# A change to a kernel

A Trainium2 kernel in raw Bass. Each change is traced through the code before it is run; then its result is given, and at the end why.

## The inputs

From the reference program:

~~~python
D_MODEL = 1024
BATCH = 1
SEQ = 2048
DEPTH = 1
HEAD_DIM = 64
MIX_WIDTH = D_MODEL
FOX_HEADS = (MIX_WIDTH // 2) // HEAD_DIM
SWA_Q_HEADS = (MIX_WIDTH // 2) // HEAD_DIM
SWA_KV_HEADS = 2
SWA_GROUP = SWA_Q_HEADS // SWA_KV_HEADS
WINDOW = 128
Q_BLOCK = 128
ROPE_THETA = 10000.0
RMS_EPS = 1e-6
FOX_W = FOX_HEADS * HEAD_DIM
SWA_W = SWA_Q_HEADS * HEAD_DIM
SWA_KV_W = SWA_KV_HEADS * HEAD_DIM
IN_SIZES = (FOX_W, FOX_W, FOX_W, FOX_HEADS, FOX_W, SWA_W, SWA_KV_W, SWA_KV_W, SWA_W)
IN_WIDTH = FOX_W * 4 + FOX_HEADS + SWA_W * 2 + SWA_KV_W * 2
N_META = 16
MIX_WIDTH_2 = D_MODEL
ATTN_WIDTH = MIX_WIDTH_2 // 2
HGRN_WIDTH = MIX_WIDTH_2 - ATTN_WIDTH
ATTN_HEADS = 8
ATTN_HEAD_DIM = ATTN_WIDTH // ATTN_HEADS
KV_RANK = 128
IDX_HEADS = 4
IDX_DIM = 64
TOPK_MAX = 256
HGRN_EXPAND = 128
HGRN_HEADS = HGRN_WIDTH // HGRN_EXPAND
HGRN_CHUNK = 64
REL_BUCKETS = 32
REL_MAX_DIST = 128
DN_ALPHA = (2 * DEPTH) ** 0.25
DN_BETA = (8 * DEPTH) ** -0.25
EPS = 1e-6
def setup_inputs(seed=0):
    out = dict(first_inputs(seed))
    for name, value in second_inputs(seed + 1).items():
        if name != "x":
            out[name + "_2"] = value
    return out
def setup_inputs(seed=0):
    import zlib
    import numpy as np
    out = dict(_drawn_inputs(seed))
    spreads = {}
    factors = {'sinks': 8.0,
     'meta_tokens_2': 6.66,
     'rel_bias_2': 8.0,
     'kv_norm_g_2': 8.0,
     'hgrn_norm_g_2': 2.851,
     'ln_b_2': 2.676}
    for name, (base, spread) in spreads.items():
        noise = np.random.default_rng([zlib.crc32(name.encode()), seed]).standard_normal(out[name].shape)
        drawn = base * np.exp(spread * noise) if base else spread * noise
        out[name] = __import__('jax').numpy.asarray(drawn.astype(out[name].dtype))
    for name, factor in factors.items():
        out[name] = (out[name] * factor).astype(out[name].dtype)
    return out
~~~

## The kernel

This version passes the check below. Parts that the changes do not touch are left out, as marked.

~~~python
import numpy as np
from contextlib import ExitStack
import concourse.bass as bass
from concourse import mybir
F32 = mybir.dt.float32
F32R = mybir.dt.float32r
BF16 = mybir.dt.bfloat16
I32 = mybir.dt.int32
ALU = mybir.AluOpType
ACT = mybir.ActivationFunctionType
AX = mybir.AxisListType
ds = bass.ds
P = 128
S = 2048
D = 1024
NT = S // P
DC = D // P
NMETA = 16
E = NMETA + S
# ... lines 20 to 22 left out
        self.eng, self.sem, self.at, self.lap, self.base = eng, sem, 0, 0, 0
    def up(self, ins):
        ins.then_inc(self.sem, 1)
        self.at += 1
        return ins
    def settle(self):
        self.eng.wait_ge(self.sem, self.lap + self.at)
    def enter(self, i, per):
        self.base, self.per, self.lap = self.at, per, i * per
    def leave(self, laps):
        assert self.at - self.base == self.per, (self.at - self.base, self.per)
        self.lap = 0
        self.at = self.base + self.per * laps
class Memory:
    def __init__(self, nc, own, used):
        self.nc, self.own, self.used = nc, own, used
    def sb(self, name, shape, dt=F32):
        return self.own.enter_context(self.nc.sbuf_tensor(name, shape, dt))
    def ps(self, name, shape, dt=F32):
        return self.own.enter_context(self.nc.psum_tensor(name, shape, dt))
    def sem(self, name):
        self.used.append(self.nc.alloc_semaphore(name=name))
        return self.used[-1]
# ... lines 46 to 51 left out
def stage_modulate(nc, used, x, c, w_ada, b_ada, g_pre, g_post, hT, gate_row, positions, inv_freq, turns):
    hT_hi, hT_lo = hT
    HALF = 12
# ... lines 55 to 66 left out
        ident = m.sb("identA", [P, P])
        ones = m.sb("onesA", [P, P])
# ... lines 69 to 75 left out
        pos, ang, turn, red = (m.sb(n, [P, 512]) for n in ("pos", "ang", "turn", "red"))
# ... lines 77 to 83 left out
        s_x = [m.sem(f"a_x_loaded{i}") for i in range(4)]
        s_const = m.sem("a_constants_made")
        s_sig = m.sem("a_sigmoid_of_c")
# ... lines 87 to 92 left out
        s_std = m.sem("a_root")
# ... lines 94 to 99 left out
        s_dve = m.sem("a_dve_own")
        s_gp = m.sem("a_pool_own")
# ... lines 102 to 282 left out
        self.products = self.full
RING = 4
# ... lines 285 to 287 left out
        self.before = before
    def tile(self):
        return self.i * self.pt + self.t0
# ... lines 291 to 298 left out
def stage_project(nc, used, tag, hT, w, jobs, forget=None):
# ... lines 300 to 309 left out
        if any(j.pieces is not None for j in jobs):
# ... lines 311 to 333 left out
        s_tick = m.sem(tag + "tick")
# ... lines 335 to 376 left out
            def load(job, n, pl):
                sp.wait_ge(s_split, pl.tile())
                if job.pieces is None:
                    sp.dma_start(w_raw[:, :, 0:job.width], wv[:, :, ds(n * job.width + job.first, job.width)]
                                 ).then_inc(s_raw, 16)
                else:
                    (a0, a1), *rest = job.pieces[n]
                    sp.dma_start(w_raw[:, :, 0:a1 - a0], wv[:, :, a0:a1]).then_inc(s_raw, 16)
                    if rest:
                        (b0, b1), = rest
                        sp.dma_start(w_raw[:, :, a1 - a0:a1 - a0 + b1 - b0], wv[:, :, b0:b1]).then_inc(s_rest, 16)
# ... lines 388 to 550 left out
H = 8
def make_masks(gp, own_, ident, mask_diag=None, mask_prev=None):
    own_.up(gp.memset(ident, 0.0))
    own_.settle()
    own_.up(gp.affine_select(out=ident, in_=ident, compare_op=ALU.not_equal, fill=1.0, base=0,
                             pattern=[[-1, P]], channel_multiplier=1))
# ... lines 557 to 569 left out
def stage_out(nc, used, tag, gated_T, part, gates, w_out, rows_in, rows_out, gate_row=None, ln=None):
# ... lines 571 to 573 left out
    with ExitStack() as own:
# ... lines 575 to 596 left out
        s_x = [m.sem(n_(f"rows_loaded{i}")) for i in range(2)]
        s_sig = m.sem(n_("sigmoid"))
# ... lines 599 to 602 left out
        s_ssq, s_var, s_std = m.sem(n_("ssq")), m.sem(n_("var")), m.sem(n_("root"))
        s_res = [m.sem(n_(f"result{i}")) for i in range(2)]
        s_st = [m.sem(n_(f"stored{i}")) for i in range(2)]
        s_dve = m.sem(n_("dve_own"))
# ... lines 607 to 750 left out
def stage_turn(nc, used, rows, meta, blocks, hT_meta, HT):
    NB = 4
    with ExitStack() as own:
        m = Memory(nc, own, used)
        ident = m.sb("identT", [P, P])
# ... lines 756 to 758 left out
        s_x = [m.sem(f"t_rows_loaded{j}") for j in range(NB)]
# ... lines 760 to 762 left out
        s_m, s_const, s_gp = m.sem("t_meta_loaded"), m.sem("t_identity"), m.sem("t_pool_own")
        s_st = m.sem("t_blocks_stored")
        s_mt, s_mh, s_ml = m.sem("t_meta_turned"), m.sem("t_meta_high"), m.sem("t_meta_low")
        block = own.enter_context(nc.Block())
        @block.sync
        def _(sp):
            sp.dma_start(mt[:], meta[:, :]).then_inc(s_m, 16)
            with sp.Fori(0, NT // NB) as i:
                for j in range(NB):
                    sp.wait_ge(s_tr[j], i)
                    sp.dma_start(xt[:, j, :], rows[ds(i * (NB * P) + j * P, P), :]).then_inc(s_x[j], 16)
        @block.gpsimd
        def _(gp):
            own_ = Tally(gp, s_gp)
            own_.up(gp.memset(ident[:], 0.0))
            own_.settle()
            gp.affine_select(out=ident[:], in_=ident[:], compare_op=ALU.not_equal, fill=1.0, base=0,
                             pattern=[[-1, P]], channel_multiplier=1).then_inc(s_const, 1)
            for b in range(2, NT // NB):
                for j in range(NB):
                    gp.wait_ge(s_lo[j], b + 1)
                for part in range(2):
                    gp.dma_start(HT[part, b - 2], blocks[part][b][:].bitcast(F32)).then_inc(s_st, 16)
            gp.wait_ge(s_st, 64)
        @block.tensor
        def _(pe):
            pe.wait_ge(s_const, 1)
            pe.wait_ge(s_m, 16)
            for k in range(DC):
                last = pe.transpose(pT[:, NB - 1, k * NMETA:(k + 1) * NMETA], mt[:, k * P:(k + 1) * P],
                                    ident[0:NMETA, 0:NMETA])
            last.then_inc(s_mt, 1)
            pe.wait_ge(s_ml, 1)
            with pe.Fori(0, NT // NB) as i:
                for j in range(NB):
                    pe.wait_ge(s_x[j], i * 16 + 16)
                    pe.wait_ge(s_lo[j], i)
                    for k in range(DC):
                        last = pe.transpose(pT[:, j, k * P:(k + 1) * P], xt[:, j, k * P:(k + 1) * P], ident[:])
                    last.then_inc(s_tr[j], 1)
        @block.scalar
        def _(act):
            act.wait_ge(s_mt, 1)
            act.activation(hT_meta[0][:], pT[:, NB - 1, 0:DC * NMETA].rearrange("p (k r) -> p k r", k=DC),
                           ACT.Copy).then_inc(s_mh, 1)
            for i in range(NT // NB):
                for j in range(NB):
                    act.wait_ge(s_tr[j], i + 1)
                    act.activation(blocks[0][i][:, :, j * P:(j + 1) * P],
                                   pT[:, j, :].rearrange("p (k r) -> p k r", k=DC), ACT.Copy).then_inc(s_hi, 1)
        @block.vector
        def _(v):
            v.wait_ge(s_mh, 1)
            v.tensor_tensor(hT_meta[1][:], pT[:, NB - 1, 0:DC * NMETA].rearrange("p (k r) -> p k r", k=DC),
                            hT_meta[0][:].bitcast(F32), ALU.subtract).then_inc(s_ml, 1)
            for i in range(NT // NB):
                for j in range(NB):
                    at = slice(j * P, (j + 1) * P)
                    v.wait_ge(s_hi, i * NB + j + 1)
                    v.tensor_tensor(blocks[1][i][:, :, at], pT[:, j, :].rearrange("p (k r) -> p k r", k=DC),
                                    blocks[0][i][:, :, at].bitcast(F32), ALU.subtract).then_inc(s_lo[j], 1)
# ... lines 824 to 993 stand in the diff
            v.wait_ge(s_c, 32)
            v.tensor_tensor(lp[:], lraw[:], lraw[:], ALU.subtract).then_inc(s_lb0, 1)
            v.wait_ge(s_lb1, 1)
            own_.up(v.reciprocal(linv[:], lexp[:]))
            own_.settle()
            own_.up(v.tensor_tensor(lp[:], lexp[:], linv[:], ALU.mult))
            own_.settle()
            own_.up(v.tensor_tensor(lb[:], lp[:], lp[:], ALU.subtract))
# ... lines 1002 to 1125 stand in the diff
RANK = 128
BUCKETS = 32
NE = NT + 1
BAND = P + 96 + NMETA
BACK = BAND - P - NMETA
PITCH = 368
def bucket_table():
    exact = BUCKETS // 2
    dist = np.maximum(P + BACK + NMETA - 1 - np.arange(PITCH), 0)
    large = exact + (np.log(np.maximum(dist, 1).astype(np.float32) / np.float32(exact)) / np.float32(np.log(128 / exact))
# ... lines 1136 to 1147 left out
def stage_lift(nc, used, CK, CKm, kv_norm_g, w_uk, w_uv, rel_bias, tables, KTs, VE, BVs, QT, QTs):
    with ExitStack() as own:
        m = Memory(nc, own, used)
        ident = m.sb("identL", [P, P])
        c, sq = m.sb("cL", [P, E]), m.sb("sqL", [P, E])
        scale = m.sb("scaleL", [P, 2, 512])
        g, eps = m.sb("gL", [P, 1]), m.sb("epsL", [P, 1])
# ... lines 1155 to 1157 left out
        cT = m.sb("cTL", [P, E])
        rb, ones, rbB = m.sb("rbL", [BUCKETS, H]), m.sb("onesL", [BUCKETS, P]), m.sb("rbBL", [BUCKETS, H, P])
# ... lines 1160 to 1168 left out
        s_in, s_const, s_gp, s_dve = (m.sem("l_" + n) for n in ("loaded", "constants", "pool_own", "dve_own"))
        s_bv, s_sq, s_ss, s_ln, s_std, s_cn = (m.sem("l_" + n) for n in (
            "bias_columns", "squares", "squares_summed", "log_mean_square", "inverse_root", "normalised"))
        s_tr, s_tc = m.sem("l_uk_turned"), m.sem("l_uk_copied")
        s_k, s_v, s_b = m.sem("l_keys"), m.sem("l_values"), m.sem("l_bias")
# ... lines 1174 to 1176 left out
        s_qh, s_ql = m.sem("l_queries_high"), m.sem("l_queries_low")
        s_kst, s_vst, s_bst = ([m.sem(f"l_{n}_stored{b}") for b in range(2)] for n in ("keys", "values", "bias"))
# ... lines 1179 to 1184 left out
        def _(sp):
# ... lines 1186 to 1215 left out
            for t in range(NE):
                rows, at = latent(t)
# ... lines 1218 to 1233 left out
        def _(v):
# ... lines 1235 to 1259 left out
            for t in range(NE):
                rows = latent(t)[0]
# ... lines 1262 to 1290 left out
        def _(pe):
# ... lines 1292 to 1315 left out
            for t in range(NE):
                rows, at = latent(t)
# ... lines 1318 to 1323 left out
NJ = S // QB4
# ... lines 1325 to 1329 left out
class Sweep:
# ... lines 1331 to 1361 left out
    def columns(self, h, j, kt):
        if self.heads[h].local:
            return max(0, kt - 4 * j) * P, min(QB4, (kt - 4 * j + 2) * P)
        return max(0, kt * P - self.meta - j * QB4), QB4
    def keys(self, j, kt):
# ... lines 1367 to 1378 left out
def stage_attend(nc, used, tag, heads, NB, rel=None, turns=None, sinks=None):
# ... lines 1380 to 1383 left out
    PVLAG, TAIL, SR, PR, MR = 2, 10, 3, 3, 6
    HALF = QB4 // 2
# ... lines 1386 to 1390 left out
    with ExitStack() as own:
        m = Memory(nc, own, used)
        n_ = lambda s: tag + s
        ident = m.sb(n_("ident"), [P, P])
# ... lines 1395 to 1413 left out
            bias = m.sb(n_("bias"), [P, 2, 3, BAND], F32R)
# ... lines 1415 to 1419 left out
            only = m.sb(n_("only"), [P, P])
        pM = m.ps(n_("pM"), [P, 2, QB4])
# ... lines 1422 to 1424 left out
        s_const = m.sem(n_("constants_made"))
        s_gp, s_dve = m.sem(n_("pool_own")), m.sem(n_("dve_own"))
# ... lines 1427 to 1430 left out
        s_v = [m.sem(n_(f"values_loaded{b}")) for b in range(NB)]
        s_z = [m.sem(n_(f"gates_loaded{b}")) for b in range(2)]
# ... lines 1433 to 1437 left out
        s_st = [m.sem(n_(f"output_stored{b}")) for b in range(2)]
# ... lines 1439 to 1489 left out
            def load_values(h):
                b = h % NB
                if h >= NB:
                    sp.wait_ge(s_pv, sw.head_unit0[h - NB + 1])
                if meta:
                    sp.dma_start(vv[0:NMETA, b, NT, 0:HD], heads[h].v[NT * P:E]).then_inc(s_v[b], 16)
                sp.dma_start(vv[:, b, 0:NT, 0:HD], heads[h].v[0:NT * P].rearrange("(t p) d -> p t d", p=P)
                             ).then_inc(s_v[b], 16)
# ... lines 1498 to 1879 left out
def stage_choose(nc, used, blocks, hT_meta, HT, w, strips, QI, KW, MK, MKT):
    CH = 512
    FREE = TOPK // P
    NQ = NT - FREE
# ... lines 1884 to 1886 left out
    RING, PER = 4, 6
# ... lines 1888 to 1890 left out
    products = [(n, q) for n, (z, s) in enumerate(tiles)
                for q in ([2 * z, 2 * z + 1] + ([4] if z == 0 and s.meta is not None else []))]
# ... lines 1893 to 1906 left out
    def group(i, kt):
        return range(kt, min(kt + 4, i + 2))
# ... lines 1909 to 1918 left out
        ident, causal = m.sb("identI", [P, P]), m.sb("causalI", [P, P])
# ... lines 1920 to 1923 left out
        key, bit, cand, low, mask = (m.sb(n + "I", [P, NQ], I32) for n in ("key", "bit", "cand", "low", "msk"))
        ones = m.sb("onesbI", [P, NQ], I32)
        T, bias, count, want, quota = (m.sb(n + "I", [P, NQ]) for n in ("T", "bias", "count", "want", "quota"))
# ... lines 1927 to 1934 left out
        eq, rank, one_row = shared[:, 0:2048], shared[:, 2048:4096], shared[:, 4096:5120].bitcast(BF16)
        turned = shared[:, 5120:6144].bitcast(BF16).rearrange("p (s a k) -> p s a k", s=4, a=4)
# ... lines 1937 to 1943 left out
        s_in, s_const, s_gp, s_dve, s_act = (m.sem("i_" + n) for n in (
            "weights_loaded", "constants", "pool_own", "dve_own", "act_own"))
# ... lines 1946 to 1950 left out
        s_mk, s_st = m.sem("i_mask"), m.sem("i_mask_stored")
        s_mt, s_mc = m.sem("i_mask_turned"), m.sem("i_mask_copied")
# ... lines 1953 to 2284 left out
def build_program(nc, x, c, positions, w_ada, b_ada, g_pre, w_in, b_fgate, sinks, w_out, g_post, meta_tokens,
# ... lines 2286 to 2289 left out
    def scratch(name, shape, dt=F32):
        return nc.dram_tensor("scratch_" + name, shape, dt, kind="Internal").ap()
    HALF = SCRATCH_ROW
    X1 = scratch("x1", (S, D))
    used = []
# ... lines 2295 to 2330 left out
    QH = scratch("qh", (HALF, S))
    FH, FHm = scratch("fh", (HALF, S)), scratch("fh_meta", (HALF, NMETA))
    IV, IVm = scratch("ih", (HALF, S)), scratch("ih_meta", (HALF, NMETA))
# ... lines 2334 to 2355 left out
        stage_choose(nc, used, [[pair[part] for pair in kept] for part in range(2)], hT_meta, HT, w_in_2, strips,
                     QI, KW, MK, MKT)
# ... lines 2358 to 2388 left out
~~~

## The check

Each version is built for the chip and then run in the instruction-level simulator with its race detector on. The run must end, and the outputs must be finite and agree with the reference within bounds. A version can fail by a data race, a semaphore race, a deadlock, NaN or inf, wrong values, a read of memory that it has not written, or a refusal by the build. The simulator fills memory that was never written with NaN and refuses most reads of bytes that still belong to an earlier tile.

## Change 1, to the kernel above

~~~diff
--- before.py
+++ after.py
@@ -824,170 +824,223 @@
 GH, GD = 4, 128
 LEVELS = [64, 32, 16, 8, 4, 2, 1]
 def stage_recur(nc, used, QH, FH, FHm, IV, IVm, lb_raw, norm_g, RR):
-    NI = 2 + len(LEVELS)
     NL = len(LEVELS)
     NG = NT // 4
+    seq = []
+    for a in range(0, GH, 2):
+        b, last = a + 1, a + 2 == GH
+        if a == 0:
+            seq += [("prepare", a), ("keys", a), ("queries", a), ("prepare", b), ("keys", b), ("queries", b),
+                    (0, a), (0, b), ("values", a), ("values", b)]
+        for l in range(1, NL + 1):
+            for h in (a, b):
+                seq.append((l, h))
+                if l == 1 and a:
+                    seq.append(("norm", h - 2))
+            if l == 4 and not last:
+                seq += [("prepare", a + 2), ("prepare", b + 2)]
+        seq += [("turn", a), ("turn", b), ("update", a), ("update", b)]
+        if last:
+            seq += [("out", a), ("out", b), ("norm", a), ("norm", b)]
+        else:
+            seq += [("keys", a + 2), ("keys", b + 2), ("out", a), ("queries", a + 2), (0, a + 2), ("out", b),
+                    ("queries", b + 2), (0, b + 2), ("values", a + 2), ("values", b + 2)]
+    order = {}
+    grid = product = 0
+    levels = {}
+    for step, h in seq:
+        if step in range(NL + 1) or step == "norm":
+            order[step, h] = grid
+            grid += 1
+        elif step in ("values", "turn", "update", "out"):
+            order[step, h] = product
+            product += NG
+    def rank(step, h):
+        return [x for s, x in seq if s == step].index(h)
+    def level_rank(l, h):
+        return [x for x in seq if x[0] in range(1, NL + 1)].index((l, h))
+    WIDE = [1 << l for l in range(NL)]
+    ROOM = {w: E if w <= NMETA // 2 else S for w in WIDE}
+    AT_PW, total = {}, 0
+    for w in WIDE:
+        AT_PW[2 * w] = total
+        total += ROOM[w] // (2 * w)
+    MERGED = 8
     with ExitStack() as own:
         m = Memory(nc, own, used)
         ident = m.sb("identG", [P, P])
-        sel = m.sb("selG", [P, 1 + NL, P], I32)
-        self_ = m.sb("selfG", [P, P])
-        raw_f, raw_q = m.sb("raw_fG", [P, E]), m.sb("raw_qG", [P, S])
-        F, kf, b = m.sb("FG", [P, E]), m.sb("kfG", [P, E]), m.sb("bG", [P, E])
-        sq, qf = m.sb("sqG", [P, S]), m.sb("qfG", [P, S])
-        reset = m.sb("resetG", [P, E], BF16)
-        X = m.sb("XG", [P, 3, E])
-        Z = [m.sb(f"ZG{j}", [P, S]) for j in range(3)]
-        Kd, QE = m.sb("KdG", [P, E]), m.sb("QEG", [P, S])
-        KdT, KdTm = m.sb("KdTG", [P, NT, P]), m.sb("KdTmG", [NMETA, P])
-        AT = m.sb("ATG", [P, NT, P])
-        St = m.sb("StG", [P, NT + 1, P])
-        Dl = m.sb("DlG", [P, NT])
-        V, Vm = m.sb("VG", [P, NT, P]), m.sb("VmG", [NMETA, P])
-        VT = m.sb("VTG", [P, E])
+        sel = m.sb("selG", [P, 5, P], I32)
+        self_ = m.sb("selfG", [P, 5, P])
+        two = lambda name, shape: [m.sb(f"{name}{b}", shape) for b in range(2)]
+        F, KS, PW, VT = two("FG", [P, E]), two("KSG", [P, E]), two("PWG", [P, total]), two("VTG", [P, E])
+        QF, QS, O, V, KdT, AT = (two(n, [P, S]) for n in ("QFG", "QSG", "OG", "VG", "KdTG", "ATG"))
+        St = two("StG", [P, NT + 1, P])
+        KdTm, Vm = two("KdTmG", [NMETA, P]), two("VmG", [NMETA, P])
         ones = m.sb("onesG", [P, P])
-        O, scale = m.sb("OG", [P, S]), m.sb("scaleG", [P, S])
-        eps = m.sb("epsG", [P, 1])
-        gn = m.sb("gnG", [P, 1])
+        eps, gn = m.sb("epsG", [P, 1]), m.sb("gnG", [P, 1])
         lraw, lexp, linv, lp, lb, oml = (m.sb(n, [P, GH]) for n in ("lraw", "lexp", "linv", "lp", "lbG", "omlG"))
         pG = m.ps("pGG", [P, 4, 4, P])
         pX = m.ps("pXG", [P, 2, 4, P])
         pM = m.ps("pMG", [P, 2, 512])
         s_c = m.sem("g_vectors_loaded")
-        s_rq, s_v = m.sem("g_qf_loaded"), m.sem("g_values_loaded")
-        s_const, s_gp, s_dve, s_act = (m.sem("g_" + n) for n in ("constants", "pool_own", "dve_own", "act_own"))
-        s_lb0, s_lb1, s_lb = m.sem("g_lb_zeroed"), m.sem("g_lb_exp"), m.sem("g_lb_made")
+        s_fl, s_ql, s_vl = ([m.sem(f"g_{n}_loaded{b}") for b in range(2)] for n in ("forget", "queries", "values"))
+        s_ident, s_zero, s_const, s_gp, s_dve = (m.sem("g_" + n) for n in ("identity", "products_blank", "constants", "pool_own", "dve_own"))
+        s_lb0, s_lb1 = m.sem("g_lb_zeroed"), m.sem("g_lb_exp")
         s_sig, s_sq = m.sem("g_sigmoid_f"), m.sem("g_sigmoid_q")
-        s_f, s_g, s_b = m.sem("g_f_made"), m.sem("g_log_f"), m.sem("g_b_made")
-        s_qk = m.sem("g_q_made")
-        s_D = m.sem("g_chunk_decay")
-        s_x, s_e, s_z = m.sem("g_difference"), m.sem("g_decay"), m.sem("g_decayed")
-        s_lv = [m.sem(f"g_level_product{k}") for k in range(4)]
-        s_pc = [m.sem(f"g_level_copied{k}") for k in range(4)]
-        s_px = [m.sem(f"g_product{k}") for k in range(2)]
-        s_xf = [m.sem(f"g_product_used{k}") for k in range(2)]
-        s_mt, s_mc, s_mu, s_m0 = (m.sem("g_meta_" + n) for n in ("turned", "copied", "product", "state"))
-        s_O = m.sem("g_o_squared")
-        s_ss, s_ln, s_std = m.sem("g_squares_summed"), m.sem("g_log_mean_square"), m.sem("g_inverse_root")
-        s_tick = [m.sem(f"g_tick{j}") for j in range(2)]
-        s_res, s_st = m.sem("g_result"), m.sem("g_stored")
-        VAL, TURN, UPD, OUT = 0, 4, 8, 12
+        s_qf, s_ki, s_qi = m.sem("g_queries_gated"), m.sem("g_keys_made"), m.sem("g_queries_decayed")
+        s_kup, s_qup = m.sem("g_keys_decayed"), m.sem("g_queries_and_blocks_decayed")
+        s_lv, s_pc = ([m.sem(f"g_level_{n}{k}") for k in range(4)] for n in ("product", "used"))
+        s_px, s_xf = ([m.sem(f"g_product{n}{k}") for k in range(2)] for n in ("", "_used"))
+        s_mv, s_mvc, s_mk, s_mkc = (m.sem("g_meta_" + n) for n in ("values", "values_copied", "keys", "keys_copied"))
+        s_mu, s_m0 = m.sem("g_meta_product"), m.sem("g_meta_state")
+        s_std, s_res, s_st = m.sem("g_inverse_root"), m.sem("g_result"), m.sem("g_stored")
+        def halves(t, w, room):
+            return t[:, 0:room].rearrange("p (n z k) -> p n z k", z=2, k=w)
+        def decays(b, w, z, room):
+            t = F[b] if w == 1 else PW[b][:, AT_PW[w]:AT_PW[w] + room // w]
+            return t[:, 0:room // w].rearrange("p (n z) -> p n z", z=2)[:, :, z:z + 1]
+        def group(step, h, g):
+            e = order[step, h] + g
+            return e % 2, e // 2
+        def columns(g):
+            return slice(512 * g, 512 * g + 512)
         block = own.enter_context(nc.Block())
         @block.sync
         def _(sp):
+            def load(h):
+                b, n = h % 2, h // 2
+                rows = slice(h * GD, (h + 1) * GD)
+                if n:
+                    sp.wait_ge(s_kup, level_rank(1, h - 2) + 1)
+                    sp.wait_ge(s_qup, level_rank(1, h - 2) + 1)
+                sp.dma_start(F[b][:, 0:S], FH[rows, :]).then_inc(s_fl[b], 16)
+                sp.dma_start(F[b][:, S:E], FHm[rows, :]).then_inc(s_fl[b], 16)
+                if n:
+                    sp.wait_ge(s_lv[3], order[0, h - 2] + 1)
+                sp.dma_start(QF[b][:], QH[rows, :]).then_inc(s_ql[b], 16)
+            def load_values(h):
+                b, n = h % 2, h // 2
+                rows = slice(h * GD, (h + 1) * GD)
+                if n:
+                    sp.wait_ge(s_mv, rank("values", h - 2) + 1)
+                sp.dma_start(VT[b][:, 0:S], IV[rows, :]).then_inc(s_vl[b], 16)
+                sp.dma_start(VT[b][:, S:E], IVm[rows, :]).then_inc(s_vl[b], 16)
+            load(0)
             with nc.allow_non_contiguous_dma(reason="a vector of 2 KB"):
                 sp.dma_start(lraw[:], lb_raw.rearrange("a (k p) -> p (a k)", p=P)).then_inc(s_c, 16)
             with nc.allow_non_contiguous_dma(reason="a vector of 512 bytes"):
                 sp.dma_start(gn[:], norm_g.rearrange("a p -> p a")).then_inc(s_c, 16)
-            with sp.Fori(0, GH) as h:
-                sp.wait_ge(s_qk, h)
-                sp.sem_inc(s_tick[0], 1)
-                sp.dma_start(raw_f[:, 0:S], FH[ds(h * GD, GD), :]).then_inc(s_rq, 16)
-                sp.dma_start(raw_f[:, S:E], FHm[ds(h * GD, GD), :]).then_inc(s_rq, 16)
-                sp.dma_start(raw_q[:], QH[ds(h * GD, GD), :]).then_inc(s_rq, 16)
-                sp.wait_ge(s_O, h)
-                sp.sem_inc(s_tick[0], 1)
-                sp.dma_start(VT[:, 0:S], IV[ds(h * GD, GD), :]).then_inc(s_v, 16)
-                sp.dma_start(VT[:, S:E], IVm[ds(h * GD, GD), :]).then_inc(s_v, 16)
+            load(1)
+            for h in range(2):
+                load_values(h)
+            for h in range(2, GH):
+                load(h)
+                load_values(h)
+            for n, h in enumerate(h for s, h in seq if s == "norm"):
+                for g in range(NG):
+                    sp.wait_ge(s_res, NG * n + g + 1)
+                    sp.dma_start(RR[h * GD:(h + 1) * GD, columns(g)], O[h % 2][:, columns(g)]).then_inc(s_st, 16)
+            sp.wait_ge(s_st, 16 * GH * NG)
         @block.gpsimd
         def _(gp):
             own_ = Tally(gp, s_gp)
             own_.up(gp.memset(ident[:], 0.0))
-            own_.up(gp.memset(AT[:], 0.0))
-            own_.up(gp.memset(reset[:], 1.0))
-            own_.up(gp.memset(ones[:], 1.0))
+            own_.up(gp.memset(self_[:], 0.0))
             own_.up(gp.memset(eps[:], 1e-6))
             own_.settle()
-            own_.up(gp.memset(reset[:, 0:S].rearrange("p (c k) -> p c k", k=P)[:, :, 0:1], 0.0))
-            own_.up(gp.memset(reset[:, S:S + 1], 0.0))
             own_.up(gp.affine_select(out=ident[:], in_=ident[:], compare_op=ALU.not_equal, fill=1.0, base=0,
                                      pattern=[[-1, P]], channel_multiplier=1))
             own_.settle()
             own_.up(gp.tensor_copy(sel[:, 0, :], ident[:]))
-            for l, w in enumerate(LEVELS):
-                own_.up(gp.memset(self_[:], 0.0))
-                own_.settle()
-                for blk in range(P // (2 * w)):
-                    own_.up(gp.memset(self_[:, blk * 2 * w + w:(blk + 1) * 2 * w], 1.0))
-                own_.settle()
-                view = self_[:].rearrange("p (n z) -> p n z", z=2 * w)
+            own_.settle()
+            gp.sem_inc(s_ident, 1)
+            for b in range(2):
+                own_.up(gp.memset(AT[b][:], 0.0))
+            own_.up(gp.memset(ones[:], 1.0))
+            own_.settle()
+            gp.sem_inc(s_zero, 1)
+            for l in range(1, 5):
+                w = WIDE[l - 1]
+                view = self_[:, l].rearrange("p (n z) -> p n z", z=2 * w)
                 nb = P // (2 * w)
+                own_.up(gp.memset(view[:, :, w:2 * w], 1.0))
+                own_.settle()
                 own_.up(gp.affine_select(out=view, in_=view, compare_op=ALU.is_ge, fill=0.0, base=0,
                                          pattern=[[-2 * w, nb], [0, 2 * w]], channel_multiplier=1))
                 own_.settle()
                 own_.up(gp.affine_select(out=view, in_=view, compare_op=ALU.is_gt, fill=0.0, base=w,
                                          pattern=[[2 * w, nb], [0, 2 * w]], channel_multiplier=-1))
                 own_.settle()
-                own_.up(gp.tensor_copy(sel[:, 1 + l, :], self_[:]))
-                own_.settle()
-            gp.sem_inc(s_const, 1)
-            with gp.Fori(0, GH) as h:
-                for j in range(NI):
-                    gp.wait_ge(s_e, h * NI + j + 1)
-                    if j >= 2:
-                        l = j - 2
-                        if l < 3:
-                            for k in range(4):
-                                gp.wait_ge(s_lv[k], h * (NL + 1))
-                        else:
-                            gp.wait_ge(s_lv[3], h * (NL + 1) + (l - 3) + 2)
-                        w = LEVELS[l]
-                        vw = lambda t: t.rearrange("p (n z k) -> p n z k", z=2, k=w)
-                        x, z = vw(X[:, j % 3, 0:S]), vw(Z[j % 3][:])
-                        gp.tensor_tensor(z[:, :, 0, :], vw(kf[:, 0:S])[:, :, 0, :], x[:, :, 0, :], ALU.mult
-                                         ).then_inc(s_gp, 1)
-                        gp.tensor_tensor(z[:, :, 1, :], vw(qf[:])[:, :, 1, :], x[:, :, 1, :], ALU.mult
-                                         ).then_inc(s_z, 1)
-                    elif j == 0:
-                        for k in range(2):
-                            gp.wait_ge(s_xf[k], h * 8)
-                        gp.tensor_tensor(Kd[:], kf[:], X[:, 0, :], ALU.mult).then_inc(s_z, 1)
-                    else:
-                        gp.tensor_tensor(QE[:], qf[:], X[:, 1, 0:S], ALU.mult).then_inc(s_z, 1)
-                gp.wait_ge(s_res, h + 1)
-                gp.dma_start(RR[ds(h * GD, GD), :], O[:]).then_inc(s_st, 16)
-            gp.wait_ge(s_st, 16 * GH)
+                own_.up(gp.tensor_copy(sel[:, l, :], self_[:, l]))
+                own_.settle()
+                gp.sem_inc(s_const, 1)
+            for step, h in seq:
+                if step not in range(1, NL + 1):
+                    continue
+                b, w = h % 2, WIDE[step - 1]
+                room = ROOM[w]
+                if w == 1:
+                    gp.wait_ge(s_ki, rank("keys", h) + 1)
+                else:
+                    gp.wait_ge(s_kup, level_rank(step - 1, h) + 1)
+                    gp.wait_ge(s_qup, level_rank(step - 1, h) + 1)
+                gp.wait_ge(s_lv[3], order[step, h] + 1)
+                keys = halves(KS[b], w, room)[:, :, 0, :]
+                gp.tensor_tensor(keys, keys, decays(b, w, 1, room).to_broadcast([P, room // (2 * w), w]), ALU.mult
+                                 ).then_inc(s_kup, 1)
         @block.scalar
         def _(act):
             act.wait_ge(s_lb0, 1)
             act.activation(lexp[:], lp[:], ACT.Exp).then_inc(s_lb1, 1)
-            with act.Fori(0, GH) as h:
-                act.wait_ge(s_rq, h * 48 + 48)
-                act.activation(F[:], raw_f[:], ACT.Sigmoid).then_inc(s_sig, 1)
-                act.activation(sq[:], raw_q[:], ACT.Sigmoid).then_inc(s_sq, 1)
-                act.wait_ge(s_f, h + 1)
-                act.activation(F[:], F[:], ACT.Ln).then_inc(s_g, 1)
-                act.wait_ge(s_b, h + 1)
-                act.activation(Dl[:], b[:, 0:S].rearrange("p (c k) -> p c k", k=P)[:, :, P - 1], ACT.Exp
-                               ).then_inc(s_D, 1)
-                def product_out(e, dst):
-                    k = e % 2
-                    act.wait_ge(s_px[k], h * 8 + e // 2 + 1)
-                    act.activation(dst, pX[:, k], ACT.Copy).then_inc(s_xf[k], 1)
-                for e in range(VAL, VAL + NG):
-                    product_out(e, V[:, 4 * e:4 * e + 4, :])
-                for j in range(NI):
-                    act.wait_ge(s_x, h * NI + j + 1)
-                    at = slice(0, E) if j == 0 else slice(0, S)
-                    act.activation(X[:, j % 3, at], X[:, j % 3, at], ACT.Exp).then_inc(s_e, 1)
-                    if j == 3:
-                        for e in range(TURN, TURN + NG):
-                            product_out(e, KdT[:, 4 * (e - TURN):4 * (e - TURN) + 4, :])
-                        act.wait_ge(s_mt, h + 1)
-                        act.activation(Vm[:], pM[0:NMETA, 0, P:2 * P], ACT.Copy)
-                        act.activation(KdTm[:], pM[0:NMETA, 0, 0:P], ACT.Copy).then_inc(s_mc, 1)
-                act.wait_ge(s_st, h * 16)
-                for e in range(OUT, OUT + NG):
-                    product_out(e, O[:, 512 * (e - OUT):512 * (e - OUT) + 512].rearrange("p (t d) -> p t d", d=P))
-                act.wait_ge(s_xf[0], h * 8 + 8)
-                act.wait_ge(s_xf[1], h * 8 + 8)
-                act.activation(sq[:], O[:], ACT.Square).then_inc(s_O, 1)
-                act.wait_ge(s_ss, h + 1)
-                act.wait_ge(s_res, h)
-                act.activation(scale[:], pG[:].rearrange("p k c t -> p (k c t)"), ACT.Ln, bias=eps[:, 0:1], scale=1.0 / GD
-                               ).then_inc(s_ln, 1)
-                act.wait_ge(s_ln, h + 1)
-                act.activation(scale[:], scale[:], ACT.Exp, scale=-0.5).then_inc(s_std, 1)
+            def product_out(step, h, g, dst):
+                k, n = group(step, h, g)
+                act.wait_ge(s_px[k], n + 1)
+                act.activation(dst, pX[:, k].rearrange("p c t -> p (c t)"), ACT.Copy).then_inc(s_xf[k], 1)
+            for step, h in seq:
+                b = h % 2
+                if step == "prepare":
+                    act.wait_ge(s_fl[b], 32 * (h // 2) + 32)
+                    act.activation(F[b][:], F[b][:], ACT.Sigmoid).then_inc(s_sig, 1)
+                    act.wait_ge(s_ql[b], 16 * (h // 2) + 16)
+                    act.activation(O[b][:], QF[b][:], ACT.Sigmoid).then_inc(s_sq, 1)
+                elif step == "values":
+                    for g in range(NG):
+                        product_out(step, h, g, V[b][:, columns(g)])
+                    act.wait_ge(s_mv, rank(step, h) + 1)
+                    act.activation(Vm[b][:], pM[0:NMETA, 0, P:2 * P], ACT.Copy).then_inc(s_mvc, 1)
+                elif step == "turn":
+                    for g in range(NG):
+                        product_out(step, h, g, KdT[b][:, columns(g)])
+                    act.wait_ge(s_mk, rank(step, h) + 1)
+                    act.activation(KdTm[b][:], pM[0:NMETA, 0, 0:P], ACT.Copy).then_inc(s_mkc, 1)
+                elif step == "out":
+                    if h + 2 < GH:
+                        act.wait_ge(s_qf, rank("prepare", h + 2) + 1)
+                    for g in range(NG):
+                        k, n = group(step, h, g)
+                        act.wait_ge(s_px[k], n + 1)
+                        act.activation(O[b][:, columns(g)], pX[:, k].rearrange("p c t -> p (c t)"), ACT.Copy)
+                        act.activation(KdT[b][:, columns(g)], pX[:, k].rearrange("p c t -> p (c t)"), ACT.Square
+                                       ).then_inc(s_xf[k], 1)
+                elif step == "norm":
+                    u = order[step, h]
+                    scale = St[b][:, 0:NT].rearrange("p t d -> p (t d)")
+                    for g in range(NG):
+                        act.wait_ge(s_lv[g], u + 1)
+                        act.activation(scale[:, columns(g)], pG[:, g].rearrange("p c t -> p (c t)"), ACT.Ln,
+                                       bias=eps[:, 0:1], scale=1.0 / GD).then_inc(s_pc[g], 1)
+                    for g in range(NG):
+                        act.wait_ge(s_pc[g], u + 1)
+                        act.activation(scale[:, columns(g)], scale[:, columns(g)], ACT.Exp, scale=-0.5).then_inc(s_std, 1)
+                elif step in range(1, NL + 1) and WIDE[step - 1] > MERGED:
+                    u, w = order[step, h], WIDE[step - 1]
+                    for g in range(NG):
+                        act.wait_ge(s_lv[g], u + 1)
+                        for at in range(0, P, 2 * w):
+                            last = act.activation(
+                                AT[b][at:at + w, columns(g)].rearrange("p (c t) -> p c t", t=P)[:, :, at + w:at + 2 * w],
+                                pG[at:at + w, g, :, at + w:at + 2 * w], ACT.Copy)
+                        last.then_inc(s_pc[g], 1)
         @block.vector
         def _(v):
             own_ = Tally(v, s_dve)
@@ -1002,124 +1055,148 @@
             own_.settle()
             own_.up(v.tensor_scalar(oml[:], lb[:], -1.0, 1.0, ALU.mult, ALU.add))
             own_.settle()
-            v.wait_ge(s_const, 1)
-            PER = 1 + 1 + NL + (NT - NG)
-            with v.Fori(0, GH) as h:
-                own_.enter(h, PER)
-                col = ds(h, 1)
-                v.wait_ge(s_sig, h + 1)
-                own_.up(v.tensor_scalar(F[:], F[:], oml[:, col], lb[:, col], ALU.mult, ALU.add))
-                own_.settle()
-                v.tensor_scalar(kf[:], F[:], -1.0, 1.0, ALU.mult, ALU.add).then_inc(s_f, 1)
-                v.wait_ge(s_sq, h + 1)
-                v.scalar_tensor_tensor(qf[:], raw_q[:], GD ** -0.5, sq[:], ALU.mult, ALU.mult).then_inc(s_qk, 1)
-                v.wait_ge(s_g, h + 1)
-                v.tensor_tensor_scan(b[:], reset[:], F[:], 0.0, ALU.mult, ALU.add).then_inc(s_b, 1)
-                v.wait_ge(s_b, h + 1)
-                def difference(j):
-                    v.wait_ge(s_z, h * NI + max(0, j - 2))
-                    x = X[:, j % 3, :]
-                    if j == 0:
-                        c3 = lambda t: t[:, 0:S].rearrange("p (c k) -> p c k", k=P)
-                        own_.up(v.tensor_tensor(c3(x), c3(b)[:, :, P - 1:P].to_broadcast([P, NT, P]), c3(b),
-                                                ALU.subtract))
-                        v.tensor_tensor(x[:, S:E], b[:, E - 1:E].to_broadcast([P, NMETA]), b[:, S:E], ALU.subtract
-                                        ).then_inc(s_x, 1)
-                    elif j == 1:
-                        v.tensor_copy(x[:, 0:S], b[:, 0:S]).then_inc(s_x, 1)
-                    else:
-                        w = LEVELS[j - 2]
-                        vw = lambda t: t.rearrange("p (n z k) -> p n z k", z=2, k=w)
-                        xb, bb = vw(x[:, 0:S]), vw(b[:, 0:S])
-                        ref = bb[:, :, 0, w - 1:w].to_broadcast([P, S // (2 * w), w])
-                        own_.up(v.tensor_tensor(xb[:, :, 0, :], ref, bb[:, :, 0, :], ALU.subtract))
-                        v.tensor_tensor(xb[:, :, 1, :], bb[:, :, 1, :], ref, ALU.subtract).then_inc(s_x, 1)
-                def level(l):
-                    for k in range(NG):
-                        v.wait_ge(s_lv[k], h * (NL + 1) + l + 1)
-                        v.sem_inc(s_tick[1], 1)
-                        v.copy_predicated(AT[:, 4 * k:4 * k + 4, :],
-                                          sel[:, l:l + 1, :].to_broadcast([P, 4, P]), pG[:, k]).then_inc(s_pc[k], 1)
-                for j in range(3):
-                    difference(j)
-                level(0)
-                difference(3)
-                v.wait_ge(s_mu, h + 1)
-                v.tensor_copy(St[:, 0, :], pM[:, 1, 0:P]).then_inc(s_m0, 1)
-                v.wait_ge(s_m0, h + 1)
-                v.wait_ge(s_D, h + 1)
-                for c in range(NT):
-                    e = UPD + c // 4
-                    if c % 4 == 0:
-                        v.wait_ge(s_px[e % 2], h * 8 + e // 2 + 1)
-                    ins = v.scalar_tensor_tensor(St[:, c + 1, :], St[:, c, :], Dl[:, c:c + 1], pX[:, e % 2, c % 4, :],
-                                                 ALU.mult, ALU.add)
-                    if c % 4 == 3:
-                        ins.then_inc(s_xf[e % 2], 1)
-                        v.wait_ge(s_xf[e % 2], h * 8 + e // 2 + 1)
-                    else:
-                        own_.up(ins)
-                        own_.settle()
-                for l in range(1, NL + 1):
-                    level(l)
-                    if l + 3 < NI:
-                        difference(l + 3)
-                v.wait_ge(s_std, h + 1)
-                v.sem_inc(s_tick[1], 1)
-                v.scalar_tensor_tensor(O[:], O[:], gn[:, 0:1], scale[:], ALU.mult, ALU.mult).then_inc(s_res, 1)
-                own_.leave(GH)
+            def level(l, h):
+                b, u = h % 2, order[l, h]
+                w = WIDE[l - 1]
+                if l == 0 or w <= MERGED:
+                    if l == 0 and h < 2:
+                        v.wait_ge(s_zero, 1)
+                    if l and h == 0:
+                        v.wait_ge(s_const, l)
+                    for g in range(NG):
+                        v.wait_ge(s_lv[g], u + 1)
+                        v.copy_predicated(AT[b][:, columns(g)].rearrange("p (c t) -> p c t", t=P),
+                                          sel[:, l:l + 1, :].to_broadcast([P, 4, P]), pG[:, g]).then_inc(s_pc[g], 1)
+                if l == 0:
+                    return
+                room = ROOM[w]
+                out = PW[b][:, AT_PW[2 * w]:AT_PW[2 * w] + room // (2 * w)].unsqueeze(2)
+                if l > 1:
+                    v.wait_ge(s_qup, level_rank(l - 1, h) + 1)
+                v.tensor_tensor(out, decays(b, w, 0, room), decays(b, w, 1, room), ALU.mult)
+                v.wait_ge(s_lv[3], u + 1)
+                late = halves(QS[b], w, S)[:, :, 1, :]
+                v.tensor_tensor(late, late, decays(b, w, 0, S).to_broadcast([P, S // (2 * w), w]), ALU.mult
+                                ).then_inc(s_qup, 1)
+            for step, h in seq:
+                b = h % 2
+                if step in range(NL + 1):
+                    level(step, h)
+                elif step == "prepare":
+                    v.wait_ge(s_sig, rank(step, h) + 1)
+                    own_.up(v.tensor_scalar(F[b][:], F[b][:], oml[:, h:h + 1], lb[:, h:h + 1], ALU.mult, ALU.add))
+                    v.wait_ge(s_sq, rank(step, h) + 1)
+                    v.scalar_tensor_tensor(QF[b][:], QF[b][:], GD ** -0.5, O[b][:], ALU.mult, ALU.mult).then_inc(s_qf, 1)
+                elif step == "keys":
+                    own_.settle()
+                    if h >= 2:
+                        v.wait_ge(s_mk, rank("turn", h - 2) + 1)
+                    v.tensor_scalar(KS[b][:], F[b][:], -1.0, 1.0, ALU.mult, ALU.add).then_inc(s_ki, 1)
+                elif step == "queries":
+                    v.wait_ge(s_qf, rank("prepare", h) + 1)
+                    if h >= 2:
+                        for g in range(NG):
+                            k, n = group("out", h - 2, g)
+                            v.wait_ge(s_px[k], n + 1)
+                    v.tensor_tensor(QS[b][:], QF[b][:], F[b][:, 0:S], ALU.mult).then_inc(s_qi, 1)
+                elif step == "update":
+                    if h >= 2:
+                        v.wait_ge(s_std, NG * (rank("norm", h - 2) + 1))
+                    v.wait_ge(s_mu, rank(step, h) + 1)
+                    v.tensor_copy(St[b][:, 0, :], pM[:, 1, 0:P]).then_inc(s_m0, 1)
+                    v.wait_ge(s_m0, rank(step, h) + 1)
+                    v.wait_ge(s_qup, level_rank(NL, h) + 1)
+                    for c in range(NT):
+                        k, n = group(step, h, c // 4)
+                        if c % 4 == 0:
+                            v.wait_ge(s_px[k], n + 1)
+                        col = AT_PW[P] + c
+                        ins = v.scalar_tensor_tensor(St[b][:, c + 1, :], St[b][:, c, :], PW[b][:, col:col + 1],
+                                                     pX[:, k, c % 4, :], ALU.mult, ALU.add)
+                        if c % 4 == 3:
+                            ins.then_inc(s_xf[k], 1)
+                            v.wait_ge(s_xf[k], n + 1)
+                        else:
+                            own_.up(ins)
+                            own_.settle()
+                elif step == "norm":
+                    for g in range(NG):
+                        v.wait_ge(s_std, NG * rank(step, h) + g + 1)
+                        v.scalar_tensor_tensor(O[b][:, columns(g)], O[b][:, columns(g)], gn[:, 0:1],
+                                               St[b][:, 4 * g:4 * g + 4].rearrange("p t d -> p (t d)"), ALU.mult, ALU.mult
+                                               ).then_inc(s_res, 1)
         @block.tensor
         def _(pe):
-            pe.wait_ge(s_const, 1)
-            with pe.Fori(0, GH) as h:
-                def level(l, lhsT, rhs):
-                    for k in range(NG):
-                        pe.wait_ge(s_pc[k], h * (NL + 1) + l)
+            def products(step, h, make, ready=None):
+                for g in range(NG):
+                    k, n = group(step, h, g)
+                    pe.wait_ge(s_xf[k], n)
+                    if ready is not None:
+                        ready(g)
+                    for c in range(4):
+                        last = make(k, 4 * g + c, c)
+                    last.then_inc(s_px[k], 1)
+            tile = lambda t: slice(t * P, (t + 1) * P)
+            pe.wait_ge(s_ident, 1)
+            for step, h in seq:
+                b = h % 2
+                if step in range(NL + 1):
+                    u = order[step, h]
+                    if step == 0:
+                        pe.wait_ge(s_ki, rank("keys", h) + 1)
+                        pe.wait_ge(s_qf, rank("prepare", h) + 1)
+                    elif step == 1:
+                        pe.wait_ge(s_qi, rank("queries", h) + 1)
+                    else:
+                        pe.wait_ge(s_kup, level_rank(step - 1, h) + 1)
+                        pe.wait_ge(s_qup, level_rank(step - 1, h) + 1)
+                    queries = QF[b] if step == 0 else QS[b]
+                    for g in range(NG):
+                        pe.wait_ge(s_pc[g], u)
                         for c in range(4):
-                            at = slice((4 * k + c) * P, (4 * k + c + 1) * P)
-                            last = pe.matmul(pG[:, k, c, :], lhsT=lhsT[:, at], rhs=rhs[:, at], start=True, stop=True)
-                        last.then_inc(s_lv[k], 1)
-                def group(e, make):
-                    k = e % 2
-                    pe.wait_ge(s_xf[k], h * 8 + e // 2)
-                    for c in range(4):
-                        last = make(k, 4 * (e % 4) + c, c)
-                    last.then_inc(s_px[k], 1)
-                pe.wait_ge(s_ln, h)
-                pe.wait_ge(s_qk, h + 1)
-                pe.wait_ge(s_f, h + 1)
-                level(0, kf, qf)
-                pe.wait_ge(s_v, h * 32 + 32)
-                for e in range(VAL, VAL + NG):
-                    group(e, lambda k, t, c: pe.transpose(pX[:, k, c, :], VT[:, t * P:(t + 1) * P], ident[:]))
-                pe.wait_ge(s_z, h * NI + 1)
-                for e in range(TURN, TURN + NG):
-                    group(e, lambda k, t, c: pe.transpose(pX[:, k, c, :], Kd[:, t * P:(t + 1) * P], ident[:]))
-                pe.wait_ge(s_mc, h)
-                pe.transpose(pM[0:NMETA, 0, P:2 * P], VT[:, S:E], ident[:])
-                pe.transpose(pM[0:NMETA, 0, 0:P], Kd[:, S:E], ident[:]).then_inc(s_mt, 1)
-                pe.wait_ge(s_mc, h + 1)
-                pe.wait_ge(s_m0, h)
-                pe.matmul(pM[:, 1, 0:P], lhsT=KdTm[:], rhs=Vm[:], start=True, stop=True).then_inc(s_mu, 1)
-                for e in range(UPD, UPD + NG):
-                    group(e, lambda k, t, c: pe.matmul(pX[:, k, c, :], lhsT=KdT[:, t, :], rhs=V[:, t, :],
-                                                       start=True, stop=True))
-                for l in range(1, NL + 1):
-                    j = l + 1
-                    pe.wait_ge(s_z, h * NI + j + 1)
-                    level(l, Z[j % 3], Z[j % 3])
-                for k in range(4):
-                    pe.wait_ge(s_pc[k], h * (NL + 1) + NL + 1)
-                def out(k, t, c):
-                    pe.matmul(pX[:, k, c, :], lhsT=St[:, t, :], rhs=QE[:, t * P:(t + 1) * P], start=True, stop=False)
-                    return pe.matmul(pX[:, k, c, :], lhsT=V[:, t, :], rhs=AT[:, t, :], start=False, stop=True)
-                for e in range(OUT, OUT + NG):
-                    group(e, out)
-                pe.wait_ge(s_O, h + 1)
-                for k in range(NG):
-                    last = pe.matmul(pG[:, k].rearrange("p c t -> p (c t)"), lhsT=ones[:], rhs=sq[:, 512 * k:512 * (k + 1)],
-                                     start=True, stop=True)
-                last.then_inc(s_ss, 1)
+                            at = tile(4 * g + c)
+                            last = pe.matmul(pG[:, g, c, :], lhsT=KS[b][:, at], rhs=queries[:, at], start=True, stop=True)
+                        last.then_inc(s_lv[g], 1)
+                elif step == "values":
+                    pe.wait_ge(s_vl[b], 32 * (h // 2) + 32)
+                    products(step, h, lambda k, t, c: pe.transpose(pX[:, k, c, :], VT[b][:, tile(t)], ident[:]))
+                    pe.wait_ge(s_mvc, rank(step, h))
+                    pe.transpose(pM[0:NMETA, 0, P:2 * P], VT[b][:, S:E], ident[:]).then_inc(s_mv, 1)
+                elif step == "turn":
+                    pe.wait_ge(s_kup, level_rank(NL, h) + 1)
+                    products(step, h, lambda k, t, c: pe.transpose(pX[:, k, c, :], KS[b][:, tile(t)], ident[:]))
+                    pe.wait_ge(s_mkc, rank(step, h))
+                    pe.transpose(pM[0:NMETA, 0, 0:P], KS[b][:, S:E], ident[:]).then_inc(s_mk, 1)
+                elif step == "update":
+                    pe.wait_ge(s_mkc, rank("turn", h) + 1)
+                    pe.wait_ge(s_mvc, rank("values", h) + 1)
+                    pe.wait_ge(s_m0, rank(step, h))
+                    pe.matmul(pM[:, 1, 0:P], lhsT=KdTm[b][:], rhs=Vm[b][:], start=True, stop=True).then_inc(s_mu, 1)
+                    def turned(g):
+                        k, n = group("turn", h, g)
+                        pe.wait_ge(s_xf[k], n + 1)
+                    products(step, h, lambda k, t, c: pe.matmul(pX[:, k, c, :], lhsT=KdT[b][:, tile(t)], rhs=V[b][:, tile(t)],
+                                                                start=True, stop=True), turned)
+                elif step == "out":
+                    u = order[NL, h]
+                    pe.wait_ge(s_qup, level_rank(NL, h) + 1)
+                    for g in range(NG):
+                        pe.wait_ge(s_pc[g], u + 1)
+                    def state(g):
+                        k, n = group("update", h, g)
+                        pe.wait_ge(s_xf[k], n + 1)
+                    def out(k, t, c):
+                        pe.matmul(pX[:, k, c, :], lhsT=St[b][:, t, :], rhs=QS[b][:, tile(t)], start=True, stop=False)
+                        return pe.matmul(pX[:, k, c, :], lhsT=V[b][:, tile(t)], rhs=AT[b][:, tile(t)], start=False, stop=True)
+                    products(step, h, out, state)
+                elif step == "norm":
+                    u = order[step, h]
+                    for g in range(NG):
+                        k, n = group("out", h, g)
+                        pe.wait_ge(s_xf[k], n + 1)
+                        pe.wait_ge(s_pc[g], u)
+                        pe.matmul(pG[:, g].rearrange("p c t -> p (c t)"), lhsT=ones[:], rhs=KdT[b][:, columns(g)],
+                                  start=True, stop=True).then_inc(s_lv[g], 1)
 IH, ID = 4, 64
 TOPK = 256
 OFF = [P * i * (i + 1) // 2 for i in range(NT + 1)]
~~~

### Trace

1. The diff, hunk by hunk.
 - Hunk 1, head: a static schedule `seq`, counters `order`, `rank`, `level_rank`, and `AT_PW` offsets; `GH = 4`, `NL = 7`, `NG = 4`.
 - Buffers: `two(...)` makes pairs indexed by `h % 2`: `F, KS, PW, VT, QF, QS, O, V, KdT, AT, St, KdTm, Vm`. PSUM `pG` (4 banks), `pX` (2), `pM` (2) stay.
 - `sync`: `load`, `load_values`, then 16 stores of `O` to `RR` on `s_st`.
 - `gpsimd`: masks for levels 0 to 4, then in-place decays of `KS`; its old store of `O` goes.
 - `scalar`: sigmoids, PSUM copies, norms, large-level copies into `AT`; the old `act.wait_ge(s_st, h * 16)` goes.
 - Hunk 2, `vector`: masks, `PW`, `QS`, state update, gain. `tensor`: the same schedule.

2. Space. New bytes per partition: `F, KS, VT` 6 x 8256 = 49536. `PW` holds 1032+516+258+129+64+32+16 = 2047 words, twice, 16376. Six pairs of `[P, S]` take 98304. `St` takes 17408, `KdTm` and `Vm` 2048, and `ident`, `sel`, `self_`, `ones` 6144. The sum is 189816 plus about 100. The removed set totals about 192160, so the stage shrank and space closes.

3. Arithmetic. Keys begin as `1 - F` and queries as `QF*F`. At width w, early keys are multiplied by the late half's total decay and late queries by the early half's. The product before that update is exact for early key, late query. Level 0 uses `QF` without decay, for the diagonal. `E = 2064 = 129*16`, so `ROOM` is divisible through w = 8, and the meta 16-block is fully decayed there. `col = AT_PW[P] + c` is the chunk decay. The values are right on paper.

4. Does `PW` have a completion signal? `v.tensor_tensor(out, ...)` carries none, but the next Vector instruction does `.then_inc(s_qup, 1)`, and the Trainium skill's PSUM page calls the VectorE queue strict FIFO. Its Vector page warns that queue order does not make a same-engine read safe, so each reader needs a wait. Pool waits `s_qup` at `level_rank(step - 1, h) + 1`; Vector's next level waits the same; the update waits `level_rank(NL, h) + 1`. Each reader waits on the later instruction's increment, and that instruction sits behind the `PW` write in the FIFO.

5. `KS` and `QS` in place. Pool and Vector write only after `s_lv[3]` reaches `order + 1`. MATMULs complete in program order, so groups 0 to 2 are read as well. Tensor's next level waits both `s_kup` and `s_qup`. Keys of head 2 wait `s_mk` of turn 0; queries of head 2 wait all four `out` groups of head 0. These close.

6. Do the two users of `s_pc` mix? The product with grid index u waits `s_pc[g] >= u`, and one increment per grid step comes from Vector (levels 0 to 4) or Scalar (5 to 7 and norm). First trip: (0,0) waits 0, and (0,1) waits 1, which only Vector's copy for head 0 can give. The chain serialises the two sources. `s_xf` works alike through `n`.

7. For head 1 that read precedes Scalar's level-5 copies on a FIFO queue, and (7,0) on Tensor waits for those through `s_pc`, before turn 0. In the other direction `update` waits `s_mkc`, before the next `values`. The bank is ordered.

8. Masks and blanks. `s_zero` guards `AT`, and `sel[:, 0]` was written and settled before it. `s_const` reaches l before level l of head 0, and later heads follow on Vector. Level-5 blocks start at partitions 0, 32, 64, 96. No operand reads unwritten bytes.

9. Loads. `F[0]` for head 2 waits `s_kup` and `s_qup` of (1,0), the last readers of `F[0]`. `QF[0]` waits `s_lv[3]` of (0,0). `VT[0]` waits `s_mv`. The two DMAs on one `s_fl[b]` are waited for at the full 32. These close too.

10. `O`, with `b = h % 2`: heads 0 and 2 share `O[0]`.
 - Scalar writes sigmoid 0 into it, and Vector's `s_qf` write consumes it. Head 2's sigmoid comes after (4,1), and `out` 0 waits `s_qf` of prepare 2. That part closes.
 - `out` 0 fills `O[0]`. `norm` 0, after (1,2), rewrites it in Vector with `s_res`. Then sync does `sp.wait_ge(s_res, NG * n + g + 1)` and `sp.dma_start(RR[...], O[h % 2][:, columns(g)]).then_inc(s_st, 16)`, which reads `O[0]`.
 - `out` 2 on Scalar does `act.activation(O[b][:, columns(g)], pX[:, k]..., ACT.Copy)`, again into `O[0]`. What orders that write behind the store's read?

11. All waits before that write. In Scalar's `out` branch, `if h + 2 < GH` is 4 < 4 for h = 2, so no wait runs there; only `s_px[k]` remains. `s_px` comes from Tensor's `out`, which waits `s_qup`, `s_pc`, and `s_xf` of `update`. Vector's update 2 waits `s_std` of norm 0, which is raised by Scalar's Exp, before the gain is even applied. Vector's FIFO puts gain 0 before update 2, so the store may have been allowed to start, but nothing reports that it ended.

12. Is completion of the store observed elsewhere? `s_st` is waited for once, `sp.wait_ge(s_st, 16 * GH * NG)` = 256, at the end of sync. Every sync load precedes the stores in program order, so no later load semaphore carries this news either. The removed version had `act.wait_ge(s_st, h * 16)` before its `out`; the new one has no counterpart. The Trainium skill's DMA page states that the completion semaphore is the ordering available to a kernel author. The read of `O[0]` and the Scalar write are therefore unordered on the same bytes.

13. Middle trip: g = 0. Store 0 reads `O[0][:, 0:512]` and `out` 2 group 0 writes `O[0][:, 0:512]`. Six level rounds lie between them in time, but no semaphore does. Heads 1 and 3 repeat it on `O[1]`. Heads 2 and 3 have no later writer, so their stores are safe.

14. Remaining places. `St[b]` used as `scale`: norm 0 writes it after `s_lv` from Tensor, which follows `out` 0; update 2 waits `s_std`, and before it Vector's level (2,3) waits for the `s_qup` increment of (1,3), which follows gain 0 in the queue. `KdT[b]` holding squares is read by norm 0 before turn 2 in Tensor order. No cycle appears: `queries` 2 waits `out` 0, which needs only work placed before it on every queue.

15. Weighing. Levels, masks, decays, PSUM banks and counters close. One fault remains: the store DMA of heads 0 and 1 reads `O[b]` while Scalar's `out` for heads 2 and 3 may overwrite it, with no path from `s_st` to Scalar. The missing order exists on every schedule, although the long gap would usually leave values intact. The forecast is that the race detector reports a data race on `OG0`.

Verdict before the run: it fails with a data race (chance of passing: 6 in 100).

### Result

The version failed with a data race.

~~~text
RaceCondition: Single-core race (core 0)
WRITE(OG0) without proper synchronization with prior op READ(OG0) that updates g_stored to 16, but this WRITE only waited on g_stored >= 0 since its last clear or decrement (8 increments before that are not counted). The prior op is SDMA packets on HWDGE queue of SP (qSPDynamicHW) engines 0,1,2,3,4,5,6,7,8,9,10,11,12,13,14,15 (#697 on engine 0).
Prior Instruction I-23725 :  SP DMACopy wait:S[g_result]>=1 out=[dt.float32@scratch_rr_set:[[2048, 128], [1, 512]]] in=[dt.float32@OG0_set:[[2048, 128], [1, 512]]] queue=qSPDynamicHW mode=Copy oob_is_err=True cce_op=AluOpType.bypass single_packet=False ant_dge_precooked=True  update:S[g_stored]+=16
Current Instruction I-24238 : ACT Activation wait:S[g_product0]>=29 out=[dt.float32@OG0_set:[[2048, 128], [1, 512]]] in=[dt.float32@pXG_set:[[1024, 128], [1, 512]], 0, 1, 0] func=ActivationFunctionType.Copy 
~~~

## Trying a fix

Steps 10 to 13 found this. `g_result>=1` marks store 0 of head 0; `g_product0>=29` is `out` 2, group 0 (index 56, so n = 28); `g_stored >= 0` is the missing wait. Since head 1's stores would mix into one count, each buffer gets its own semaphore.

~~~diff
--- before.py
+++ after.py
@@ -894,5 +894,6 @@
         s_mv, s_mvc, s_mk, s_mkc = (m.sem("g_meta_" + n) for n in ("values", "values_copied", "keys", "keys_copied"))
         s_mu, s_m0 = m.sem("g_meta_product"), m.sem("g_meta_state")
-        s_std, s_res, s_st = m.sem("g_inverse_root"), m.sem("g_result"), m.sem("g_stored")
+        s_std, s_res = m.sem("g_inverse_root"), m.sem("g_result")
+        s_st = [m.sem(f"g_stored{b}") for b in range(2)]
         def halves(t, w, room):
             return t[:, 0:room].rearrange("p (n z k) -> p n z k", z=2, k=w)
@@ -940,6 +941,7 @@
                 for g in range(NG):
                     sp.wait_ge(s_res, NG * n + g + 1)
-                    sp.dma_start(RR[h * GD:(h + 1) * GD, columns(g)], O[h % 2][:, columns(g)]).then_inc(s_st, 16)
-            sp.wait_ge(s_st, 16 * GH * NG)
+                    sp.dma_start(RR[h * GD:(h + 1) * GD, columns(g)], O[h % 2][:, columns(g)]).then_inc(s_st[h % 2], 16)
+            for b in range(2):
+                sp.wait_ge(s_st[b], 16 * NG * (GH // 2))
         @block.gpsimd
         def _(gp):
@@ -1017,4 +1019,6 @@
                     if h + 2 < GH:
                         act.wait_ge(s_qf, rank("prepare", h + 2) + 1)
+                    if h >= 2:
+                        act.wait_ge(s_st[b], 16 * NG * (h // 2))
                     for g in range(NG):
                         k, n = group(step, h, g)
~~~

`out` 2 and 3 now wait for 64 on their buffer's semaphore, all four earlier stores; the next increments there follow that wait through `s_res`. The final waits ask 128 each. The stores need only `norm` 0 and 1, placed earlier on every queue, so no cycle forms. One more semaphore makes 43, against 44 in the old stage. The remaining risk is a fault in the last outputs and norms, or wrong values, which the first race hid. Chance of passing: 86 in 100.

The patched version passed the check.

The pass confirms that the wait clears the reported race with no deadlock or wrong value behind it; the patched version was not run on a chip. It cures the fault: a missing completion wait is supplied. Its three hunks were tested only together. "The stores need only `norm` 0 and 1" is false: sync also issues them behind the loads of heads 2 and 3. Those waits also rest on earlier work. Given up: `out` group 0 could start after store 0 alone, with a semaphore per group of each buffer.

## Why change 1 failed

The deciding rule is on the Trainium skill's DMA page: the completion semaphore is the ordering available to a kernel author, and only its full count means that all data moved. Before the change, `act.wait_ge(s_st, h * 16)` ahead of Scalar's `out` protected `O`.

A chip would be exposed too: a late store would send head 2's output into head 0's rows; not run.

The trace in hindsight. The forecast before the run was right. Steps 10 to 12 decided it, and step 13 named the exact pair that the message reports. Step 15's remark that the gap "would usually leave values intact" is a guess that no run tests. The patched version kept the rest of the change and passed, so for the simulator no fault showed in what steps 2 to 9 and 14 cover. The like pair on `O[1]`, heads 1 and 3, is not in the message but gets the same wait.

To carry over. When a rewrite moves a DMA store out of a buffer that another engine refills, check that the refill is ordered, by its own wait or through another engine's, after a wait on that store's completion semaphore, with a count that stores of a sibling buffer cannot meet.
